# A change to a kernel

A Trainium2 kernel in raw Bass. Each change is traced through the code before it is run; then its result is given, and at the end why.

## The inputs

From the reference program:

~~~python
D_MODEL = 2048
BATCH = 1
SEQ = 256
DEPTH = 1
N_MEM = 256
NORM_EPS = 1e-6
SSD_WIDTH = D_MODEL // 2
SSD_HEAD_DIM = 64
SSD_HEADS = SSD_WIDTH // SSD_HEAD_DIM
SSD_GROUPS = 2
SSD_HEADS_PER_GROUP = SSD_HEADS // SSD_GROUPS
SSD_STATE = 128
SSD_CONV = 4
SSD_CHUNK = 128
SSD_CONV_DIM = SSD_WIDTH + 2 * SSD_GROUPS * SSD_STATE
SSD_IN = SSD_WIDTH + SSD_CONV_DIM + SSD_HEADS
RWKV_WIDTH = D_MODEL - SSD_WIDTH
RWKV_HEAD_DIM = 64
RWKV_HEADS = RWKV_WIDTH // RWKV_HEAD_DIM
RWKV_DECAY_RANK = 96
RWKV_AAA_RANK = 96
RWKV_GATE_RANK = 256
RWKV_IN = 3 * RWKV_WIDTH + RWKV_DECAY_RANK + RWKV_AAA_RANK + RWKV_GATE_RANK
RWKV_LN_EPS = 64e-5
MIX_WIDTH = SSD_WIDTH + RWKV_WIDTH
D_IN = SSD_IN + RWKV_IN
XATTN_HEADS = 4
XATTN_HEAD_DIM = D_MODEL // XATTN_HEADS
D_FF = 4 * D_MODEL
N_Q_HEADS = 16
N_KV_HEADS = 2
HEAD_DIM = 64
Q_PER_KV = N_Q_HEADS // N_KV_HEADS
WINDOW = 128
BLOCK = 128
ATTN_WIDTH = N_Q_HEADS * HEAD_DIM
KV_WIDTH = N_KV_HEADS * HEAD_DIM
SSM_GROUP = 16
def setup_inputs(seed=0):
    out = dict(first_inputs(seed))
    for name, value in second_inputs(seed + 1).items():
        if name != "x":
            out[name + "_2"] = value
    return out
def setup_inputs(seed=0):
    import zlib
    import numpy as np
    out = dict(_drawn_inputs(seed))
    spreads = {}
    factors = {'ssd_conv_b': 5.883,
     'ssd_norm_g': 4.377,
     'rwkv_w2': 6.392,
     'rwkv_a0': 3.647,
     'rwkv_k_k': 4.021,
     'rwkv_k_a': 2.707,
     'rwkv_ln_w': 7.649,
     'rwkv_ln_b': 8.0,
     'norm_x_g': 8.0,
     'norm_mem_g': 8.0,
     'norm_ffn_g': 2.973,
     'attn_norm_g_2': 6.805,
     'b_in_2': 4.392,
     'attn_sinks_2': 17.051,
     'ssm_a_re_2': 64.0,
     'ssm_a_im_2': 30.192,
     'ssm_log_dt_2': 37.48,
     'ssm_b_re_2': 41.376,
     'ssm_b_im_2': 46.216,
     'ssm_c_re_2': 42.456,
     'ssm_c_im_2': 42.584,
     'b_glu_2': 8.0,
     'ffn_norm_g_2': 3.642,
     'conv_b_2': 5.382,
     'final_norm_g_2': 7.755}
    for name, (base, spread) in spreads.items():
        noise = np.random.default_rng([zlib.crc32(name.encode()), seed]).standard_normal(out[name].shape)
        drawn = base * np.exp(spread * noise) if base else spread * noise
        out[name] = __import__('jax').numpy.asarray(drawn.astype(out[name].dtype))
    for name, factor in factors.items():
        out[name] = (out[name] * factor).astype(out[name].dtype)
    return out
~~~

## The kernel

This version passes the check below. Parts that the changes do not touch are left out, as marked.

~~~python
from contextlib import ExitStack
from dataclasses import dataclass
import numpy as np
import concourse.bass as bass
from concourse import mybir
F32 = mybir.dt.float32
F32R = mybir.dt.float32r
I32 = mybir.dt.int32
ACT = mybir.ActivationFunctionType
ALU = mybir.AluOpType
AX = mybir.AxisListType
P = 128
T = 256
D = 2048
KT = D // P
EPS = 1e-6
UNIT = 256
SCRATCH = 1024
BASE = 128 + SCRATCH
LINE = 512
ACT_AT = 160
PART_AT = ACT_AT + 64
CK = 4
RING = 4
RW = 1024 // P
# ... lines 26 to 31 left out
U_TILES = C0 + 2
RANK = 96
DT_ROW = RANK
NH = 16
Q = 128
NCH = T // Q
LEVELS = 7
# ... lines 39 to 44 stand in the diff
FT2 = FF2 // P
ST = 16
QT = ST // 4
# ... lines 48 to 56 left out
def constants():
# ... lines 58 to 62 left out
    parts = [i == j, i < j, i <= j, i > j, i >= 0 * j, (i // 64) == (j // 64), (i // 16) == (j // 16),
# ... lines 64 to 69 left out
        self.at, self.n = {}, 0
    def add(self, name, cols):
        self.at[name] = (self.n, cols)
# ... lines 73 to 138 left out
class Stream:
    def __init__(self, nc, stack, dram):
        self.nc, self.dram = nc, dram
        def sb(name, shape, dt=F32):
            return stack.enter_context(nc.sbuf_tensor(name, shape, dt))
        def sem(name):
            return stack.enter_context(nc.semaphore(name))
        self.x = sb("x", [P, KT, T])
        at = BASE + KT * T * 4
        room = sb("a0_room", [P, (ACT_AT - at) % LINE // 4])
        self.a0 = sb("a0", [P, KT, 2, T], F32R)
# ... lines 150 to 158 left out
        room = sb("stage_room", [P, (ACT_AT - at) % LINE // 4])
        self.acc = stack.enter_context(nc.psum_tensor("acc", [P, 4, 512], F32))
        self.work = stack.enter_context(nc.psum_tensor("work", [P, 4, 512], F32))
        self.s_raw = [sem(f"raw_loaded{i}") for i in range(RING)]
        self.s_hi = sem("high_split")
        self.s_lo = sem("low_split")
# ... lines 165 to 184 left out
    def par(self, name, i=None, n=1):
        at, cols = PARAMS.at[name]
        if i is None:
            return self.prm[:, at:at + cols]
        return self.prm[:, at + i:at + i + n] if isinstance(i, int) else self.prm[:, bass.ds(i + at, n)]
    def gain(self, g, i):
# ... lines 191 to 202 stand in the diff
        room = sb("end_room", [P, (LINE - 128) // 4])
        self.ta = sb("ta", [P, 2, T])
        self.tb = sb("tb", [P, 2, 2, T + 4])
        if not parts:
            return
        self.th = sb("th", [P, 2, 2, T])
        self.tq = sb("tq", [P, 2, T])
    def phase(self, name, w, units, nc_, body, act, kind, **kw):
        ph = Phase(name, self.dram.get(w), units, nc_, body, act, kind, **kw)
        k = KINDS[kind]
        t = self.total
        ph.base = dict(t)
        ph.k = k
# ... lines 216 to 237 left out
    def sp(self, eng, ph, skip=0):
        def step(v, j):
            for k in range(ph.nc):
                c = (v - j) * ph.nc + (j * ph.nc + k)
                if not (isinstance(c, int) and c < skip):
                    self.load(eng, ph, c, j * ph.nc + k)
        self.loop(eng, ph, step)
    def load(self, eng, ph, c, n):
# ... lines 246 to 254 stand in the diff
            def step(v, j, ph=ph, last=last):
                first = emit if ph is phs[0] and isinstance(v, int) else None
                if ph.lead:
# ... lines 258 to 282 left out
    def act_split(self, eng, ph, v, j, emit=None, squares=None):
# ... lines 284 to 290 left out
    def act_chunk(self, eng, ph, v, j, k):
        c0 = ph.base["c"]
        n = j * ph.nc + k
        slot = (c0 + n) % RING
        eng.wait_ge(self.s_raw[slot], (v - j) * ph.nc * (16 // RING) + 16 * ((c0 + n) // RING + 1))
        at_least(eng, self.s_used, (v - j) * ph.nc + (c0 + n - RING + 1))
        eng.activation(self.hi[:, slot, :], self.raw[:, slot, :], ACT.Copy).then_inc(self.s_hi, 1)
# ... lines 298 to 307 left out
    def emit_low(self, eng, ph, pv):
        eng.wait_ge(self.s_ehigh, ph.base["emits"] * KT // 2 + pv + 1)
# ... lines 310 to 313 left out
    def act_finish(self, eng, ph, v, s):
# ... lines 315 to 337 left out
        elif kind == "z":
            eng.activation(pair(ph.out, v, ph.t0), self.tb[:, s, :, 3:3 + T], ACT.Silu).then_inc(done, 1)
# ... lines 340 to 348 left out
    def dve(self, eng, phs, aside=None, at=None, emit=None, last=None, finish=True, beside=None):
        at = at or phs[-1]
        for ph in phs:
# ... lines 352 to 376 left out
    def split_low(self, eng, ph, v, j, k):
        n = j * ph.nc + k
        slot = (ph.base["c"] + n) % RING
        eng.wait_ge(self.s_hi, (v - j) * ph.nc + (ph.base["c"] + n + 1))
        eng.tensor_tensor(self.lo[:, slot, :], self.raw[:, slot, :],
                          self.hi[:, slot, :].bitcast(F32), ALU.subtract).then_inc(self.s_lo, 1)
    def evacuate(self, eng, ph, v, s):
# ... lines 384 to 389 left out
        steps = [0]
        def link(ins):
            steps[0] += 1
            ins.then_inc(self.s_link, 1)
            eng.wait_ge(self.s_link, v * k.links + (b["links"] + steps[0]))
# ... lines 395 to 482 left out
    def gained_low(self, eng, ph, v):
        eng.wait_ge(self.s_ghigh, v + (ph.base["gain"] + 1))
# ... lines 485 to 491 left out
        for ph in phs:
# ... lines 493 to 499 left out
        if ph.kind in ("gained", "sumsq"):
# ... lines 501 to 515 left out
    def pe(self, eng, phs, beside=None):
        for ph in phs:
# ... lines 518 to 524 left out
    def unit(self, eng, ph, v, j, beside=None):
# ... lines 526 to 530 left out
        for k in range(ph.nc):
# ... lines 532 to 534 left out
            slot = (b["c"] + n) % RING
            eng.wait_ge(self.s_lo, (v - j) * ph.nc + (b["c"] + n + 1))
            if isinstance(v, int) and v == 0 and ph.after:
                if self.emitted(ph):
                    eng.wait_ge(self.s_elow, ph.after.base["emits"] * KT // 2 + 2 * (k + 1))
                elif ph.after.kind == "gained":
                    eng.wait_ge(self.s_glow, ph.after.base["gain"] + 2 * (k + 1))
                else:
                    eng.wait_ge(self.s_pool, ph.after.base["pool"] + 2 * (k + 1))
            for t in range(2):
                out = self.acc[:, s, t * T:(t + 1) * T]
                for q in range(CK):
                    kt = CK * k + q
# ... lines 548 to 563 left out
    def sum_squares(self, eng, ph):
        if self.emitted(ph):
            if ph.x_ready:
                ph.x_ready(eng)
            eng.wait_ge(self.s_esq, (ph.after.base["emits"] + 1) * KT // 2)
# ... lines 569 to 574 left out
        eng.wait_ge(self.s_pool, ph.base["pool"])
# ... lines 576 to 583 left out
def semaphores(nc, stack):
    taken = []
    def release():
        nc.clear_and_free_semaphores(taken)
        nc.all_engine_barrier()
    stack.callback(release)
    def sem(name):
        taken.append(nc.alloc_semaphore(name=name))
        return taken[-1]
    return sem
class Link:
    def __init__(self, eng, s):
        self.eng, self.s, self.n = eng, s, 0
# ... lines 597 to 604 left out
def rwkv_prepare(nc, dram, s, u, b, low, lw):
    with ExitStack() as st:
        sem = semaphores(nc, st)
# ... lines 608 to 613 left out
        xs = alloc(nc, st, "xs", [P, 32, 16])
        tmp = alloc(nc, st, "tmp16", [P, 2, 16, 16])
        f1, kk, bb, kr, vt, bt, kt, sfac, xpk, zpk = (b[n] for n in (
# ... lines 617 to 634 left out
        hat, kht, scd, evd, eva, tts = (sem(n) for n in (
            "b_and_k_ready", "k_hat_ready", "blocks_scored", "blocks_by_vector", "blocks_by_scalar", "hats_turned"))
        slot = lambda psum, i: psum[:, i // 2, (i % 2) * T:(i % 2 + 1) * T]
# ... lines 638 to 645 left out
        with nc.Block() as block:
            @block.tensor
            def _(eng):
# ... lines 649 to 679 left out
                for c, bank in enumerate((s.work, s.acc)):
# ... lines 681 to 689 left out
                    ins.then_inc(scd, 1)
# ... lines 691 to 699 left out
            def _(eng):
# ... lines 701 to 716 left out
                eng.activation(f2[:], f1[:], ACT.Exp, scale=E_HALF).then_inc(ps, 1)
                eng.wait_ge(ps, 1)
                eng.activation(f1[:], f1[:], ACT.Exp, scale=-E_HALF)
                eng.activation(sfac[:], karg[:], ACT.Exp, scale=-E_HALF).then_inc(ex, 1)
# ... lines 721 to 723 left out
                for c in range(NCH):
                    eng.wait_ge(scd, c + 1)
# ... lines 726 to 730 left out
            def _(eng):
# ... lines 732 to 779 left out
                eng.tensor_tensor(v, v, s.acc[:].rearrange("p a b -> p (a b)"), ALU.mult).then_inc(bvr, 1)
                eng.tensor_tensor(chunks(k), chunks(k), f2[:, :, 1:Q + 1], ALU.mult).then_inc(kht, 1)
                for c in range(NCH):
                    eng.wait_ge(scd, c + 1)
# ... lines 784 to 806 left out
def rwkv_chunks(nc, dram, s, u, b, low, lw):
    FIRST = 4
    NL = LEVELS - FIRST
    with ExitStack() as st:
        sem = semaphores(nc, st)
# ... lines 812 to 815 left out
        sp = b["f1"][:].rearrange("p a q -> p (a q)")[:, 0:RW * P].rearrange("p (j h n) -> p j h n", h=2, n=64)
        bb, kr, vt, bt, kt, sfac, xpk, zpk = (b[n] for n in ("bb", "kr", "vt", "bt", "kt", "sfac", "xpk", "zpk"))
# ... lines 818 to 834 left out
        with nc.Block() as block:
            @block.sync
            def _(eng):
                eng.dma_start(low[:], dram["g2"]).then_inc(lw, 16)
            @block.gpsimd
            def _(eng):
                for m in range(4):
                    for gi in range(2):
                        it = 2 * m + gi
                        at_least(eng, ur, it - 1)
                        one, mask = block_diagonal(zpk, it)
                        eng.tensor_tensor(split(zm[:, gi]), one, mask, ALU.mult).then_inc(zz, 1)
                    for q in range(FIRST, LEVELS - 1):
                        for gi in range(2):
                            it = 2 * m + gi
                            n = NL * 2 * m + 2 * (q - FIRST) + gi
                            if q == FIRST:
                                eng.wait_ge(mk, 2 * it + 1)
                            at_least(eng, pr, n - 1)
                            eng.tensor_tensor(lt[:, gi], ab[:, gi, :, 0, :], tops(f"lev{q}"), ALU.mult).then_inc(ltr, 1)
            @block.vector
            def _(eng):
                eng.memset(sp, 0.0).then_inc(sw, 1)
# ... lines 858 to 899 left out
            def _(eng):
# ... lines 901 to 928 left out
            def _(eng):
                for m in range(4):
# ... lines 931 to 997 left out
                    for gi in range(2):
# ... lines 999 to 1009 left out
                        if c == 0:
                            for j, hh, h in heads(it):
                                hd = 2 * j + hh
                                out = banks[gi][64 * hh:64 * hh + 64, 2, 64 * (h % 2):64 * (h % 2) + 64]
                                cols = slice(64 * hd, 64 * hd + 64)
# ... lines 1015 to 1024 stand in the diff
        flat = lambda t: t.rearrange("p a t -> p (a t)")
        y, bonus = u[:, R0:R0 + RW, :], u[:, V0:V0 + RW, :]
        bones = s.const("half_ones")
        ms, md, sq, vs, ro, iv, vb, gs, fin, hi, lk = (sem(n) for n in (
            "mean_sums", "centred", "centred_squared", "variance_sums",
            "deviation_ready", "deviation_inverse", "deviation_back", "gate_product", "mixed", "mixed_high",
# ... lines 1031 to 1036 stand in the diff
                    eng.matmul(s.work[:, q, :], bones, flat(y)[:, 512 * q:512 * q + 512],
                               start=True, stop=True).then_inc(ms, 1)
                for j in range(RW):
                    eng.wait_ge(sq, j // 2 + 1)
                    ins = eng.matmul(s.acc[0:16, 0, 0:T], s.const("sel")[:, 16 * j:16 * j + 16], kk[:, j, :],
                                     start=j == 0, stop=j == RW - 1)
                ins.then_inc(vs, 1)
                eng.wait_ge(lw, 48)
# ... lines 1045 to 1057 left out
            def _(eng):
                for q in range(4):
                    cols = slice(512 * q, 512 * q + 512)
                    eng.wait_ge(md, q + 1)
                    eng.activation(flat(kk[:])[:, cols], flat(yv[:])[:, cols], ACT.Square).then_inc(sq, 1)
                eng.wait_ge(vs, 1)
                eng.activation(inv[:], s.acc[0:16, 0, 0:T], ACT.Sqrt, scale=1.0 / 64,
                               bias=s.eps[0:16, 1:2]).then_inc(ro, 1)
                for h in range(2):
                    eng.wait_ge(fin, h + 1)
                    eng.activation(s.a0[:, RW + 4 * h:RW + 4 * h + 4, 0, :], yv[:, 4 * h:4 * h + 4, :],
                                   ACT.Copy).then_inc(hi, 1)
            @block.vector
            def _(eng):
# ... lines 1072 to 1093 left out
                                      s.work[:, 2 * h:2 * h + 2, :].rearrange("p a b -> p (a b)"),
                                      ALU.mult).then_inc(fin, 1)
                for h in range(2):
# ... lines 1097 to 1111 stand in the diff
        dtt, da, ax, ex, rz, z2, pl = (alloc(nc, st, n, [P, NCH, NH]) for n in (
            "dtt", "da", "ax", "ex", "rz", "z2", "pl"))
        ea = alloc(nc, st, "ea", [P, NH])
        dec = alloc(nc, st, "dec", [P, NH])
        self.s, self.wr = s, wr
        xdt = u[:, 2 * RW:3 * RW, :].rearrange("p a t -> p (a t)").rearrange("p (c n) -> p c n", c=NCH)
# ... lines 1118 to 1134 left out
        self.low = sem("ssd_low")
# ... lines 1136 to 1207 left out
        def scalar(eng):
# ... lines 1209 to 1241 left out
            for g in range(2):
                eng.wait_ge(outr, 3 + g)
                eng.activation(s.a0[:, 4 * g:4 * g + 4, 0, :], ys[:, 4 * g:4 * g + 4, :], ACT.Copy).then_inc(hir, 1)
# ... lines 1245 to 1251 left out
        def vector(eng):
# ... lines 1253 to 1258 left out
            raw = s.work[:, 0, 0:2 * P].rearrange("p (c n) -> p c n", c=NCH)[:, :, DT_ROW:DT_ROW + NH]
# ... lines 1260 to 1337 left out
            for g in range(2):
# ... lines 1339 to 1341 left out
                eng.tensor_tensor(s.a0[:, h, 1, :], ys[:, h, :], s.a0[:, h, 0, :].bitcast(F32),
                                  ALU.subtract).then_inc(self.low, 1)
        self.tensor, self.scalar, self.pool, self.vector = tensor, scalar, pool, vector
class MemoryNorm:
    def __init__(self, dram, s, vx, kx, scan, sem):
        self.dram, self.s, self.scan = dram, s, scan
# ... lines 1348 to 1354 left out
    def sp(self, eng, q):
        if q == 0:
            eng.wait_ge(self.scan.low, 2)
        n = KT * T // 4
        eng.dma_start(self.flat[:, q * n:(q + 1) * n], self.dram["mem"][:, q * n:(q + 1) * n]).then_inc(self.loaded[q], 16)
# ... lines 1360 to 1364 left out
    def act(self, eng, v):
        s = self.s
        if v in (0, 1):
            for q in (2 * v, 2 * v + 1):
                eng.wait_ge(self.loaded[q], 16)
                eng.activation(self.sq[:, 4 * q:4 * q + 4, :], self.mem[:, 4 * q:4 * q + 4, :],
                               ACT.Square).then_inc(self.squared, 1)
        if v == 4:
            eng.wait_ge(self.summed, 1)
            eng.activation(self.root, s.work[:, 0, 0:T], ACT.Sqrt, scale=1.0 / D, bias=s.eps[:, 0:1]).then_inc(self.rooted, 1)
        if v in (6, 7):
            for kt in range(KT // 2 * (v - 6), KT // 2 * (v - 5)):
                if kt % 4 == 0:
                    eng.wait_ge(self.scaled, kt // 4 + 1)
                ins = eng.activation(s.a0[:, kt, 0, :], self.mem[:, kt, :], ACT.Copy, scale=s.par("norm_mem_g", kt))
            ins.then_inc(self.high, 1)
    def dve(self, eng, v):
# ... lines 1382 to 1390 left out
        if v in (6, 7):
            eng.wait_ge(self.high, v - 5)
            for kt in range(KT // 2 * (v - 6), KT // 2 * (v - 5)):
                ins = eng.scalar_tensor_tensor(out=s.a0[:, kt, 1, :], in0=self.mem[:, kt, :],
                                               scalar=s.par("norm_mem_g", kt), in1=s.a0[:, kt, 0, :].bitcast(F32),
                                               op0=ALU.mult, op1=ALU.subtract)
            ins.then_inc(self.low, 1)
    def pool(self, eng):
        linked = Link(eng, self.link)
        eng.wait_ge(self.squared, 4)
# ... lines 1401 to 1414 stand in the diff
                h, t = i // 2, i % 2
                for d in range(4):
                    ins = eng.matmul(bank(i)[:, 0:T], qx[:, 4 * h + d, t * P:(t + 1) * P], kx[:, 4 * h + d, :],
                                     start=d == 0, stop=d == 3)
                ins.then_inc(scd, 1)
# ... lines 1420 to 1440 left out
        def _(eng):
            for i in range(8):
                eng.wait_ge(mxd, i + 1)
                eng.activation(pe_[:, i, :], bank(i)[:, 0:T], ACT.Exp, bias=mx[:, i:i + 1], scale=scale,
                               accum_out=sm[:, i:i + 1]).then_inc(exd, 1)
            for h in range(XH):
                eng.wait_ge(trd, h + 1)
                eng.activation(pt[:, h].rearrange("p m q -> p (m q)"), bank(h), ACT.Copy).then_inc(cpd, 1)
            for n in range(8):
                eng.wait_ge(pvd, n + 1)
                eng.activation(a1[:, 2 * n:2 * n + 2, 0, :], bank(4 + n % 4).rearrange("p (a t) -> p a t", a=2),
                               ACT.Copy).then_inc(hid, 1)
        @block.vector
        def _(eng):
            link = Link(eng, lk)
            for i in range(8):
                eng.wait_ge(scd, i + 1)
                link(eng.tensor_reduce(mx[:, i:i + 1], bank(i)[:, 0:T], AX.X, ALU.max))
                eng.tensor_scalar(mx[:, i:i + 1], mx[:, i:i + 1], -scale, None, ALU.mult).then_inc(mxd, 1)
            for i in range(8):
                eng.wait_ge(exd, i + 1)
                link(eng.reciprocal(sm[:, i:i + 1], sm[:, i:i + 1]))
                eng.tensor_scalar(pe_[:, i, :], pe_[:, i, :], sm[:, i:i + 1], None, ALU.mult).then_inc(nrd, 1)
            for n in range(8):
                eng.wait_ge(hid, n + 1)
                eng.tensor_tensor(a1[:, 2 * n:2 * n + 2, 1, :], bank(4 + n % 4).rearrange("p (a t) -> p a t", a=2),
                                  a1[:, 2 * n:2 * n + 2, 0, :].bitcast(F32), ALU.subtract).then_inc(lod, 1)
def stream_block(nc, s, phs):
    with nc.Block() as block:
        @block.sync
        def _(eng):
            for ph in phs:
                s.sp(eng, ph)
        @block.scalar
        def _(eng):
            s.act(eng, phs)
        @block.vector
        def _(eng):
            s.dve(eng, phs)
        @block.gpsimd
        def _(eng):
            s.pool(eng, phs)
# ... lines 1483 to 1492 stand in the diff
        a1 = alloc(nc, st, "a1", [P, KT, 2, T], F32R)
        with ExitStack() as qkv:
            qx, kx = (alloc(nc, qkv, n, [P, KT, T]) for n in ("qx", "kx"))
# ... lines 1496 to 1502 stand in the diff
                memory = MemoryNorm(dram, s, vx, kx, scan, sem)
                k = s.phase("wk", "wk", 8, 4, 2, s.a0, "plain", out=kx, ready=lambda eng: eng.wait_ge(memory.low, 2))
                v = s.phase("wv", "wv", 8, 4, 2, s.a0, "tok", out=vx)
                phs = [ws, q, k, v]
# ... lines 1507 to 1513 stand in the diff
                                memory.sp(eng, c - 4)
                        s.sp(eng, ws, skip=8)
                        for ph in phs[1:]:
                            s.sp(eng, ph)
                    @block.scalar
                    def _(eng):
                        scan.scalar(eng)
                        s.act(eng, phs, beside=(q, memory.act))
                    @block.vector
                    def _(eng):
                        scan.vector(eng)
                        s.dve(eng, phs, last=wr, beside=(q, memory.dve))
                    @block.gpsimd
                    def _(eng):
                        scan.pool(eng)
                        s.pool(eng, [ws])
                        memory.pool(eng)
                    @block.tensor
                    def _(eng):
                        for n in range(wr.units):
                            s.unit(eng, wr, n, n, beside=scan.tensor)
                        s.pe(eng, phs, beside=(q, memory.pe))
            with ExitStack() as xs:
# ... lines 1537 to 1544 stand in the diff
        sm, rt, rs, nm = (sem(g + n) for n in ("_sum", "_root", "_rstd", "_normed"))
        @block.tensor
        def _(eng):
            for t in range(2):
                ins = eng.matmul(s.work[:, 3, 0:T], s.const("ones"), s.sq[:, t, :], start=t == 0, stop=t == 1)
            ins.then_inc(sm, 1)
        @block.scalar
        def _(eng):
            eng.wait_ge(sm, 1)
            eng.activation(s.root[:], s.work[:, 3, 0:T], ACT.Sqrt, scale=1.0 / D, bias=s.eps[:, 0:1]).then_inc(rt, 1)
        @block.vector
        def _(eng):
            eng.wait_ge(rt, 1)
            eng.reciprocal(s.rstd[:], s.root[:]).then_inc(rs, 1)
            eng.wait_ge(rs, 1)
            for kt in range(KT):
                eng.scalar_tensor_tensor(out=s.x[:, kt, :], in0=s.x[:, kt, :], scalar=s.par(g, kt), in1=s.rstd[:],
                                         op0=ALU.mult, op1=ALU.mult).then_inc(nm, 1)
        if out_dram is not None:
            @block.sync
            def _(eng):
                for q in range(4):
                    eng.wait_ge(nm, 4 * q + 4)
                    eng.dma_start(out_dram[:, 1024 * q:1024 * q + 1024],
                                  s.x[:, 4 * q:4 * q + 4, :].rearrange("p a t -> p (a t)")).then_inc(rs, 16)
                eng.wait_ge(rs, 65)
# ... lines 1571 to 1586 left out
        eng.scalar_tensor_tensor(out=s.x[:, kt, :], in0=s.x[:, kt, :], scalar=s.par(g, kt), in1=self.first,
                                 op0=ALU.mult, op1=ALU.mult)
class StateTables:
    def __init__(self, nc, dram, s, stack, states, sem):
        self.dram, self.s, self.states = dram, s, states
# ... lines 1592 to 1604 left out
    def sp_inputs(self, eng):
        for n, d in (("c_re", self.cr), ("c_im", self.ci)):
            eng.dma_start(d[:], self.dram[n]).then_inc(self.loaded, 16)
    def sp_store(self, eng, half):
        eng.wait_ge(self.built, half + 1)
        for i in range(2):
            eng.dma_start(self.states[2 * half + i], self.tab[:, i, :]).then_inc(self.stored, 16)
    def stores_done(self, eng):
        eng.wait_ge(self.stored, 64)
    def act_steps(self, eng):
        eng.activation(self.dt[:], self.s.par("ldt"), ACT.Exp).then_inc(self.steps, 1)
    def act_waves(self, eng):
# ... lines 1617 to 1620 left out
    def dve_inverse(self, eng):
        eng.wait_ge(self.angles, 1)
        eng.reciprocal(self.den[:], self.den[:]).then_inc(self.inverse, 1)
    def pool_angles(self, eng):
# ... lines 1625 to 1638 left out
        eng.wait_ge(self.steps, 1)
# ... lines 1640 to 1679 left out
    def pool_tables(self, eng, half):
# ... lines 1681 to 1683 left out
        for i in range(2):
# ... lines 1685 to 1702 left out
            for k, src in enumerate((self.gr, self.gi)):
                for b in range(QT):
                    for g in range(2):
                        rows, at = slice(64 * g, 64 * g + 64), 32 * b + 16 * g
                        ins = eng.tensor_copy(placed[rows, k, b, at:at + 16], src[rows, QT * q + b, :])
                if i == 0 or k == 0:
# ... lines 1709 to 1719 stand in the diff
        self.s, self.ua, self.ah, self.pa = s, ua, ah, pa
        flat = tab[:].rearrange("p a b -> p (a b)")
        self.sc = [flat[:, 2048 * g:2048 * g + 2048] for g in range(3)]
        self.kz = keys.rearrange("p (g h) t -> p g h t", g=2)
        self.vtk = s.root[:].rearrange("p (m d) -> p m d", m=2)
        self.pt = probs.rearrange("p (a b) t -> p a (b t)", a=2)
# ... lines 1726 to 1743 left out
    def pe(self, eng, c):
# ... lines 1745 to 1766 left out
        if c == 19:
            eng.wait_ge(self.copied, 8)
            eng.wait_ge(self.low, 1)
# ... lines 1770 to 1772 left out
        if c == 22:
            eng.wait_ge(self.copied, 12)
            eng.wait_ge(self.low, 2)
            self.outputs(eng, 3)
    def turn_values(self, eng):
        s = self.s
        eng.wait_ge(s.s_evac, self.pa.base["evac"] + V2 // 2 + 1)
# ... lines 1780 to 1809 left out
    def outputs(self, eng, i):
        g = (0, 0, 1, 2)[i]
        n, hs, w = self.heads(g)
        pt = self.pt[:, g % 2]
# ... lines 1814 to 1866 left out
    def copy_probs(self, eng, g, b):
# ... lines 1868 to 1871 left out
        eng.activation(self.pt[:, g % 2, 512 * b:512 * b + 512], src, ACT.Copy).then_inc(self.copied, 1)
# ... lines 1873 to 1909 left out
    def place_keys(self, eng):
        eng.wait_ge(self.zeroed, 1)
        eng.wait_ge(self.s.s_evac, self.pa.base["evac"] + K2 // 2 + 1)
# ... lines 1913 to 1953 left out
    def output_low(self, eng, i):
        eng.wait_ge(self.high, i + 1)
        eng.tensor_tensor(self.of_output(i, 1), self.out_bank(i).rearrange("p (a q) -> p a q", a=4),
                          self.of_output(i, 0).bitcast(F32), ALU.subtract).then_inc(self.low, 1)
class StateSpace:
    LEAD = 4
    EACH = 9
    def __init__(self, dram, s, ua, pa, gates, window, states, tab, xr, xi, bq, sem):
        self.dram, self.s, self.ua, self.pa, self.gates, self.window = dram, s, ua, pa, gates, window
        self.states, self.tab, self.xrs, self.xis, self.bq = states, tab, xr, xi, bq
# ... lines 1964 to 1966 left out
        (self.lk, self.bu, self.bu_read, self.made, self.summed, self.mixed, self.gelu, self.high,
         self.low) = (sem("space_" + n) for n in (
# ... lines 1969 to 1974 left out
    def load_inputs(self, eng, q):
# ... lines 1976 to 1979 left out
        eng.dma_start(self.bq[q % 2], self.dram["b5"][q]).then_inc(self.inputs_in[q % 2], 16)
    def load_tables(self, eng, q):
# ... lines 1982 to 1985 left out
        eng.dma_start(self.tab[:, q % 2, :], self.states[q]).then_inc(self.tables_in[q % 2], 16)
    def sp(self, eng, c):
        if c == 1:
            self.load_tables(eng, 0)
            self.load_tables(eng, 1)
        if c == 10:
            self.load_inputs(eng, 2)
        if c == 20:
            self.load_inputs(eng, 3)
        if c == 21:
            self.load_tables(eng, 2)
        if c == 30:
            self.load_tables(eng, 3)
    def pe(self, eng, c):
        if c == 0:
            eng.wait_ge(self.window.copied, 12)
            eng.wait_ge(self.s.s_evac, self.pa.base["evac"] + self.pa.units)
# ... lines 2003 to 2022 left out
    def outputs(self, eng, q):
        eng.wait_ge(self.made, q + 1)
        if q < 2:
            eng.wait_ge(self.window.low, q + 3)
# ... lines 2027 to 2033 left out
    def act_last(self, eng):
# ... lines 2035 to 2038 left out
        eng.wait_ge(s.s_used, self.gates.base["c"] + self.gates.units * self.gates.nc)
        eng.wait_ge(self.gelu, 4)
        eng.activation(s.a0[:, 0:4, 0, :], ua[:, S2:S2 + 4, :], ACT.Copy).then_inc(self.high, 1)
    def dve_last(self, eng):
# ... lines 2043 to 2045 left out
        eng.tensor_tensor(s.a0[:, 0:4, 1, :], self.ua[:, S2:S2 + 4, :], s.a0[:, 0:4, 0, :].bitcast(F32),
                          ALU.subtract).then_inc(self.low, 1)
    def output(self, eng, q):
        eng.wait_ge(self.summed, q + 1)
        eng.scalar_tensor_tensor(out=self.ua[:, S2 + q, :], in0=self.ua[:, S2 + q, :], scalar=self.s.par("d2", q),
                                 in1=self.ybank(q), op0=ALU.mult, op1=ALU.add).then_inc(self.mixed, 1)
    def dve(self, eng, previous):
# ... lines 2053 to 2071 left out
        for _ in range(self.LEAD):
            one()
        for q in range(4):
# ... lines 2075 to 2078 left out
            for p in range(2):
# ... lines 2080 to 2115 left out
                        self.output(eng, q - 1)
                else:
                    ins.then_inc(self.made, 1)
# ... lines 2119 to 2129 stand in the diff
        slp = alloc(nc, st, "slp", [P, 2 * NH])[:, 0:NH]
        small = [alloc(nc, st, n, [P, 2, NH]) for n in ("mxs", "nmx")]
        ah = alloc(nc, st, "ah", [P, KT // 2, 2, T], F32R)
        ua = alloc(nc, st, "ua", [P, GA2, T])
        with ExitStack() as early:
            tab = alloc(nc, early, "s_tab", [P, 2, S5_COLS])
# ... lines 2136 to 2142 stand in the diff
                         after=fo if q == 0 else None, sum_after=q == 0)
            if q < 3:
                down = s.phase("ffn2", "ffn2", 8, 4, 2, a1, "acc", w0=32 * q, after=up)
            else:
                down = s.phase("ffn2", "ffn2", 8, 4, 2, a1, "gained", out=s.a0, w0=32 * q, after=up, g=s.gg[:],
# ... lines 2148 to 2154 left out
        pa = s.phase("in_a", "w_in_2", GA2 // 2, 4, 2, s.a0, "bias", out=ua, g="b_in", after=ffn[-1], sum_after=True,
                     double=norm)
        w0, raw = 4 * GA2 // 2, 6
# ... lines 2158 to 2160 left out
        window = WindowAttention(s, ua, ah, pa, tab, xr[0], ub[:, KT:2 * KT, :], small, slp, sem)
        space = StateSpace(dram, s, ua, pa, ps, window, states, tab, xr, xi, bq, sem)
        ba = s.phase("br_attn", "br_attn", 4, 2, 2, ah, "br_attn", out=ub,
                     ready=lambda eng: eng.wait_ge(window.low, 4))
        g1 = s.phase("glu_g", "glu", 2, 1, 4, s.a0, "glu_gate", out=gl, g="b_glu", g0=4,
                     ready=lambda eng: eng.wait_ge(space.low, 1))
        g2 = s.phase("glu_v", "glu", 2, 1, 4, s.a0, "glu_val", out=s.a0, t0=4, src=gl, w0=2)
        bb = s.phase("br_attn", "br_attn", 4, 2, 2, ah, "br_attn", out=ub, t0=8, w0=8)
        bs = s.phase("br_ssm", "br_ssm", 8, 1, 8, s.a0[:, 4:8], "br_ssm", out=a2, src=ub, g0=KT, after=g2, lead=True)
        wo = s.phase("w_out_2", "w_out_2", 8, 4, 2, a2, "gained", out=s.a0, g="ffn2_g", after=bs)
        phs = [ba, g1, g2, bb, bs, wo]
        for q, t0 in enumerate((0, KT, 2 * KT)):
            n = min(KT, FT2 - t0)
            gate = s.phase("gate", "up_gate", n // 2, 4, 2, s.a0, "gate", out=ub, g="c2", g0=3 * t0, p0=t0,
                           taps=3, w0=2 * t0, after=wo if q == 0 else None, sum_after=q == 0)
            val = s.phase("val", "up_val", n // 2, 4, 2, s.a0, "val", out=a2, src=ub, w0=2 * t0)
# ... lines 2177 to 2189 stand in the diff
                        tables.sp_store(eng, 1)
                s.sp(eng, pa)
                tables.stores_done(eng)
                for c in range(pw.units * pw.nc):
                    s.load(eng, pw, c, c)
# ... lines 2195 to 2197 left out
                for c in range(ps.units * ps.nc):
                    s.load(eng, ps, c, c)
                    space.sp(eng, c)
                for ph in phs:
# ... lines 2202 to 2209 stand in the diff
                for v in range(ps.units):
                    s.act_split(eng, ps, v, v)
                    if 2 * v < raw:
                        eng.wait_ge(s.s_free, pw.base["u"] + 2 * v + 2)
                        for i in range(4 * v, 4 * v + 4):
                            eng.activation(ub[:, i, :], ub[:, i, :], ACT.Sigmoid, bias=s.par("b_in", GA2 + i))
                    if v:
                        s.act_finish(eng, ps, v - 1, (ps.base["u"] + v - 1) % 2)
# ... lines 2218 to 2224 stand in the diff
                    v, k = divmod(c, 4)
                    s.split_low(eng, pw, v, v, k)
                    if k == 3 and v:
                        s.evacuate(eng, pw, v - 1, (pw.base["u"] + v - 1) % 2)
                    elif k == 3:
                        s.evacuate(eng, pa, pa.units - 1, (pw.base["u"] - 1) % 2)
                    window.dve(eng, c)
                    if c < KT:
                        norm.apply(eng, "final1_g", c)
                space.dve(eng, pw)
                s.dve(eng, phs, aside=space.dve_last, at=ba, last=ps)
            @block.gpsimd
            def _(eng):
                eng.tensor_tensor(s.gg[:], s.par("final1_g"), s.par("norm2_g"), ALU.mult)
                tables.pool_angles(eng)
                s.pool(eng, ffn[0:2])
                tables.pool_factors(eng)
                tables.pool_tables(eng, 0)
                s.pool(eng, ffn[2:6])
                tables.pool_tables(eng, 1)
                s.pool(eng, ffn[6:])
                tables.stores_done(eng)
                window.pool(eng)
                s.pool(eng, phs)
            @block.tensor
            def _(eng):
                s.pe(eng, ffn + [pa])
                for v in range(pw.units):
                    s.unit(eng, pw, v, v, beside=window.pe)
                for v in range(ps.units):
                    s.unit(eng, ps, v, v, beside=space.pe)
                space.outputs(eng, 3)
                s.pe(eng, phs)
    final_norm(nc, s, "final2_g", out_dram)
def build(nc, dram, out_dram):
    with ExitStack() as whole:
        s = Stream(nc, whole, dram)
        s_load = [whole.enter_context(nc.semaphore(f"inputs_loaded{i}")) for i in range(4)]
# ... lines 2263 to 2272 stand in the diff
    eng.memset(s.eps[:, 0:1], EPS)
    eng.memset(s.eps[:, 1:2], RWKV_EPS)
    eng.memset(s.tb[:], 0.0).then_inc(s_zero, 1)
def mixers(nc, dram, s, s_load, s_prm, s_const, s_zero):
    with ExitStack() as st:
        u = alloc(nc, st, "u", [P, U_TILES, T])
        low = alloc(nc, st, "low", [P, 2, 1024])
        lw = semaphores(nc, st)("low_rank_loaded")
        with ExitStack() as rg:
            s.ring(rg, "_in")
            def loaded(eng, pv):
                if pv % 2 == 0:
                    eng.wait_ge(s_load[pv // 2], 16)
            emit = s.phase("emit", "", KT // 2, 0, 2, None, "emit", out=s.a0, g="norm_mix_g", src=loaded,
                           squares=u[:, 2 * KT:3 * KT, :])
            rw = s.phase("rwkv_in", "w_in", RWKV_TILES // 2, 4, 2, s.a0, "rwkv", out=u, after=emit,
                           sum_after=True, x_ready=lambda eng: eng.wait_ge(s_const, 16))
# ... lines 2290 to 2293 left out
            with nc.Block() as block:
                @block.sync
                def _(eng):
                    n = KT * T // 4
                    flat = s.x[:].rearrange("p a b -> p (a b)")
                    eng.dma_start(s.prm[:], dram["prm"]).then_inc(s_prm, 16)
                    for c in range(RING):
                        eng.dma_start(flat[:, c * n:(c + 1) * n], dram["x"][:, c * n:(c + 1) * n]).then_inc(s_load[c], 16)
                        s.load(eng, rw, c, c)
                    eng.dma_start(s.consts[:], dram["consts"]).then_inc(s_const, 16)
                    s.sp(eng, rw, skip=RING)
                    s.sp(eng, z)
                    s.sp(eng, conv)
                    eng.dma_start(low[:, 0, :], dram["w2"]).then_inc(lw, 16)
                    eng.dma_start(low[:, 1, :], dram["a2"]).then_inc(lw, 16)
                @block.scalar
                def _(eng):
                    eng.wait_ge(s_zero, 1)
                    eng.activation(s.eps[:, 2:3], s.eps[:, 0:1], ACT.Copy)
                    eng.wait_ge(s_prm, 16)
                    s.act(eng, phs, emit=emit)
                @block.vector
                def _(eng):
                    zero_pads(eng, s, s_zero)
                    eng.wait_ge(s_zero, 1)
                    eng.wait_ge(s_prm, 16)
                    s.dve(eng, phs, emit=emit)
# ... lines 2321 to 2328 stand in the diff
        a.reshape(rows // (CK * P), CK, P, cols // UNIT, UNIT).transpose(3, 0, 2, 1, 4)
        .reshape(-1, P, CK * UNIT))
def columns(v):
# ... lines 2332 to 2335 left out
def lay_out(i):
# ... lines 2337 to 2354 left out
    def states(a):
# ... lines 2356 to 2409 left out
def kernel(**inputs):
# ... lines 2411 to 2414 left out
    dram = {n: nc.dram_tensor("in_" + n, a.shape, F32, kind="ExternalInput").ap() for n, a in arrays.items()}
    out = nc.dram_tensor("out_dram", (P, KT * T), F32, kind="ExternalOutput").ap()
# ... lines 2417 to 2420 left out
~~~

## The check

Each version is built for the chip and then run in the instruction-level simulator with its race detector on. The run must end, and the outputs must be finite and agree with the reference within bounds. A version can fail by a data race, a semaphore race, a deadlock, NaN or inf, wrong values, a read of memory that it has not written, or a refusal by the build. The simulator fills memory that was never written with NaN and refuses most reads of bytes that still belong to an earlier tile.

## Change 1, to the kernel above

~~~diff
--- before.py
+++ after.py
@@ -39,6 +39,7 @@
 E_HALF = float(np.exp(-0.5))
 RWKV_EPS = 64e-5
 XH, XD = 4, 512
+NEXT_RING = 21504
 Q2, K2, V2, S2, GA2, GS2 = 0, 8, 9, 10, 14, 30
 U2_TILES = 46
 FF2 = 5632
@@ -191,12 +192,13 @@
         if isinstance(g, str):
             return self.par(g, i)
         return g[:, i:i + 1] if isinstance(i, int) else g[:, bass.ds(i, 1)]
-    def ring(self, stack, tag, parts=True):
+    def ring(self, stack, tag, parts=True, raw=None):
         nc = self.nc
         def sb(name, shape, dt=F32):
             return stack.enter_context(nc.sbuf_tensor(name + tag, shape, dt))
+        place = sb("raw", [P, RING, CK * UNIT])
+        self.raw = place if raw is None else raw
         room = sb("ring_room", [P, (PART_AT - ACT_AT) // 4])
-        self.raw = sb("raw", [P, RING, CK * UNIT])
         self.hi = sb("hi", [P, RING, CK * UNIT], F32R)
         room = sb("low_room", [P, 128 // 4])
         self.lo = sb("lo", [P, RING, CK * UNIT], F32R)
@@ -246,9 +248,11 @@
         slot = (ph.base["c"] + n) % RING
         at_least(eng, self.s_lo, c + (ph.base["c"] - RING + 1))
         eng.dma_start(self.raw[:, slot, :], ph.w[c + ph.w0]).then_inc(self.s_raw[slot], 16)
-    def prefetch(self, eng, ph):
+    def prefetch(self, eng, ph, raw):
+        eng.wait_ge(self.s_lo, ph.base["c"])
         for c in range(RING):
-            self.load(eng, ph, c, c)
+            slot = (ph.base["c"] + c) % RING
+            eng.dma_start(raw[:, slot, :], ph.w[c + ph.w0]).then_inc(self.s_raw[slot], 16)
     def act(self, eng, phs, aside=None, emit=None, at=None, last=None, finish=True, beside=None):
         at = at or phs[-1]
         for ph in phs:
@@ -1015,10 +1019,12 @@
                                 eng.matmul(out, bt[:, cols], us[:, gi, column(h):column(h) + 64], start=True, stop=False)
                                 ins = eng.matmul(out, kt[:, cols], vt[:, 0, cols], start=False, stop=True)
                             ins.then_inc(sr, 1)
-def rwkv_output(nc, s, u, b, low, lw):
+def rwkv_output(nc, s, u, b, low, lw, wr):
     with ExitStack() as st:
         sem = semaphores(nc, st)
         g2 = low
+        room = alloc(nc, st, "next_room", [P, (NEXT_RING - U_TILES * T - 2 * 1024 - 16 * (Q + 1) - 2 * RW * T)])
+        raw = alloc(nc, st, "next_raw", [P, RING, CK * UNIT])
         yv = alloc(nc, st, "yv", [P, RW, T])
         inv = alloc(nc, st, "yinv", [16, T])
         kk = b["kk"]
@@ -1031,6 +1037,9 @@
             "vector_link_o"))
         slot = lambda psum, i: psum[:, i // 2, (i % 2) * T:(i % 2 + 1) * T]
         with nc.Block() as block:
+            @block.sync
+            def _(eng):
+                s.prefetch(eng, wr, raw)
             @block.tensor
             def _(eng):
                 for q in range(4):
@@ -1097,15 +1106,20 @@
                     eng.wait_ge(hi, h + 1)
                     eng.tensor_tensor(s.a0[:, RW + 4 * h:RW + 4 * h + 4, 1, :], yv[:, 4 * h:4 * h + 4, :],
                                       s.a0[:, RW + 4 * h:RW + 4 * h + 4, 0, :].bitcast(F32), ALU.subtract)
+    return raw
 def rwkv(nc, dram, s, u, low, lw):
+    wr = s.phase("w_out_r", "w_out_r", 8, 2, 2, s.a0[:, 8:16], "acc")
     with ExitStack() as st:
         b = {n: alloc(nc, st, n, shape) for n, shape in (
-            ("f1", [P, 2 * RW, Q + 1]), ("kk", [P, RW, T]), ("bb", [P, RW, T]),
-            ("kr", [P, RW, NCH, 2, Q]), ("vt", [P, NCH, 1024]), ("bt", [P, 1024]), ("kt", [P, 1024]),
-            ("sfac", [P, RW]), ("xpk", [P, 16 * 32]), ("zpk", [P, 16 * 32]))}
-        rwkv_prepare(nc, dram, s, u, b, low, lw)
-        rwkv_chunks(nc, dram, s, u, b, low, lw)
-        rwkv_output(nc, s, u, b, low, lw)
+            ("f1", [P, 2 * RW, Q + 1]), ("kk", [P, RW, T]), ("bb", [P, RW, T]))}
+        with ExitStack() as early:
+            b.update({n: alloc(nc, early, n, shape) for n, shape in (
+                ("kr", [P, RW, NCH, 2, Q]), ("vt", [P, NCH, 1024]), ("bt", [P, 1024]), ("kt", [P, 1024]),
+                ("sfac", [P, RW]), ("xpk", [P, 16 * 32]), ("zpk", [P, 16 * 32]))})
+            rwkv_prepare(nc, dram, s, u, b, low, lw)
+            rwkv_chunks(nc, dram, s, u, b, low, lw)
+        raw = rwkv_output(nc, s, u, b, low, lw, wr)
+    return wr, raw
 class ChunkedScan:
     LEAD = 4
     def __init__(self, nc, st, s, u, sem, wr):
@@ -1401,14 +1415,19 @@
         for n in (8, 4, 2):
             linked(eng.tensor_tensor(self.sq[:, 0:n, :], self.sq[:, 0:n, :], self.sq[:, n:2 * n, :], ALU.add))
         eng.tensor_tensor(self.sq[:, 0, :], self.sq[:, 0, :], self.sq[:, 1, :], ALU.add).then_inc(self.added, 1)
-def cross_attention(nc, s, qx, kx, vx, pe_, pt, stats, a1, sem):
+def cross_attention(nc, s, qx, kx, vx, pe_, pt, stats, a1, sem, fo):
     scale = XD ** -0.5
     mx, sm = stats[:, 0:8], stats[:, 8:16]
     (scd, mxd, exd, nrd, trd, cpd, pvd, hid, lod, lk) = (sem(n) for n in (
         "scores", "maxima", "exps", "probs_normed", "probs_turned", "probs_copied", "outputs",
         "outputs_high", "outputs_low", "vector_link_x"))
     bank = lambda i: (s.work if i < 4 else s.acc)[:, i % 4, :]
+    raw = qx[:].rearrange("p (r a) t -> p r (a t)", r=RING)
     with nc.Block() as block:
+        @block.sync
+        def _(eng):
+            eng.wait_ge(scd, 8)
+            s.prefetch(eng, fo, raw)
         @block.tensor
         def _(eng):
             for i in range(8):
@@ -1483,10 +1502,9 @@
         @block.tensor
         def _(eng):
             s.pe(eng, phs)
-def attentions(nc, dram, s, u):
+def attentions(nc, dram, s, u, wr, raw):
     with ExitStack() as st:
         sem = semaphores(nc, st)
-        wr = s.phase("w_out_r", "w_out_r", 8, 2, 2, s.a0[:, 8:16], "acc")
         with ExitStack() as early:
             place = alloc(nc, early, "u_place", [P, U_TILES, T])
             scan = ChunkedScan(nc, early, s, u, sem, wr)
@@ -1496,7 +1514,8 @@
             vx = alloc(nc, qkv, "vx", [P, 2, D])
             with ExitStack() as rg:
                 room = alloc(nc, rg, "scan_room", [P, 2 * LINE])
-                s.ring(rg, "_x")
+                s.ring(rg, "_x", raw=raw)
+                assert 4 * NEXT_RING == 4 * (KT * 2 * T + 3 * KT * T + 2 * LINE)
                 ws = s.phase("w_out_s", "w_out_s", 8, 2, 4, s.a0, "gained", out=a1, g="norm_x_g",
                              ready=lambda eng: eng.wait_ge(scan.low, 2))
                 q = s.phase("wq", "wq", 8, 4, 8, a1, "scaled", out=qx, after=ws, sum_after=True)
@@ -1507,7 +1526,7 @@
                 with nc.Block() as block:
                     @block.sync
                     def _(eng):
-                        s.sp(eng, wr)
+                        s.sp(eng, wr, skip=RING)
                         for c in range(8):
                             s.load(eng, ws, c, c)
                             if c >= 4:
@@ -1537,8 +1556,9 @@
                 pe_ = alloc(nc, xs, "probs", [P, 8, T])
                 pt = alloc(nc, xs, "probs_t", [P, XH, 2, T])
                 stats = alloc(nc, xs, "stats", [P, 16])
-                cross_attention(nc, s, qx, kx, vx, pe_, pt, stats, a1, semaphores(nc, xs))
-    return a1
+                fo = s.phase("wo", "wo", 8, 4, 2, a1, "gained", out=s.a0, g="norm_ffn_g")
+                cross_attention(nc, s, qx, kx, vx, pe_, pt, stats, a1, semaphores(nc, xs), fo)
+    return a1, fo, qx[:].rearrange("p (r a) t -> p r (a t)", r=RING)
 def final_norm(nc, s, g, out_dram=None):
     with ExitStack() as st, nc.Block() as block:
         sem = semaphores(nc, st)
@@ -1709,11 +1729,6 @@
                     link(ins)
         ins.then_inc(self.built, 1)
         eng.wait_ge(self.built, half + 1)
-def clear_pads(nc, s):
-    with nc.Block() as block:
-        @block.vector
-        def _(eng):
-            eng.memset(s.tb[:], 0.0)
 class WindowAttention:
     BANKS = 4
     def __init__(self, s, ua, ah, pa, tab, keys, probs, small, slp, sem):
@@ -2119,11 +2134,11 @@
                     eng.wait_ge(self.made, q + 1)
         while done[0] < chunks:
             one()
-def feed_forwards(nc, dram, s, a1, out_dram, states):
+def feed_forwards(nc, dram, s, a1, fo, raw, out_dram, states):
     with ExitStack() as st:
         sem = semaphores(nc, st)
         ub = alloc(nc, st, "ub", [P, 2 * KT, T])
-        s.ring(st, "_2")
+        s.ring(st, "_2", raw=raw)
         with ExitStack() as early:
             tables = StateTables(nc, dram, s, early, states, sem)
             s.tq2 = alloc(nc, early, "tq2", [P, 2, T])
@@ -2136,7 +2151,6 @@
             reals = alloc(nc, early, "s_xr", [P, 2, QT, T])
             small += [alloc(nc, early, n, [P, 2, NH]) for n in ("smw", "skw")]
         a2 = alloc(nc, st, "a2", [P, KT, 2, T], F32R)
-        fo = s.phase("wo", "wo", 8, 4, 2, a1, "gained", out=s.a0, g="norm_ffn_g")
         ffn = [fo]
         for q in range(4):
             up = s.phase("ffn1", "ffn1", 8, 4, 2, s.a0, "relu2", out=a1, w0=32 * q,
@@ -2177,13 +2191,20 @@
             down = s.phase("down", "down", 8, n // 4, 4 if n % 16 else 2, a2, "sumsq" if q == 2 else "acc",
                            w0=32 * q, after=val)
             phs += [gate, val, down]
-        clear_pads(nc, s)
+        cleared = sem("pads_cleared")
+        def steps(eng, v):
+            if v == 0:
+                tables.act_steps(eng)
+        def clear_pads(eng, v):
+            if v == 0:
+                eng.memset(s.tb[:], 0.0).then_inc(cleared, 1)
+                eng.wait_ge(cleared, 1)
         with nc.Block() as block:
             @block.sync
             def _(eng):
                 tables.sp_inputs(eng)
                 for ph in ffn:
-                    s.sp(eng, ph)
+                    s.sp(eng, ph, skip=RING if ph is fo else 0)
                     if ph is ffn[3]:
                         tables.sp_store(eng, 0)
                     if ph is ffn[7]:
@@ -2202,8 +2223,7 @@
                     s.sp(eng, ph)
             @block.scalar
             def _(eng):
-                tables.act_steps(eng)
-                s.act(eng, ffn + [pa], aside=tables.act_waves, at=ffn[1], finish=False)
+                s.act(eng, ffn + [pa], aside=tables.act_waves, at=ffn[1], finish=False, beside=(fo, steps))
                 for c in range(pw.units * pw.nc):
                     s.act_chunk(eng, pw, c // 4, c // 4, c % 4)
                     window.act(eng, c)
@@ -2218,7 +2238,7 @@
                 s.act(eng, phs, aside=space.act_last, at=ba, last=ps)
             @block.vector
             def _(eng):
-                s.dve(eng, ffn, aside=tables.dve_inverse, at=ffn[1], finish=False)
+                s.dve(eng, ffn, aside=tables.dve_inverse, at=ffn[1], finish=False, beside=(fo, clear_pads))
                 tables.stores_done(eng)
                 s.dve(eng, [pa], last=ffn[-1], finish=False)
                 for c in range(pw.units * pw.nc):
@@ -2263,10 +2283,10 @@
         s_const = whole.enter_context(nc.semaphore("constants_loaded"))
         s_prm = whole.enter_context(nc.semaphore("parameters_loaded"))
         s_zero = whole.enter_context(nc.semaphore("pads_zeroed"))
-        u = mixers(nc, dram, s, s_load, s_prm, s_const, s_zero)
+        u, wr, raw = mixers(nc, dram, s, s_load, s_prm, s_const, s_zero)
         states = nc.dram_tensor("state_tables", (4, P, S5_COLS), F32, kind="Internal").ap()
-        a1 = attentions(nc, dram, s, u)
-        feed_forwards(nc, dram, s, a1, out_dram, states)
+        a1, fo, raw = attentions(nc, dram, s, u, wr, raw)
+        feed_forwards(nc, dram, s, a1, fo, raw, out_dram, states)
 def alloc(nc, stack, name, shape, dt=F32):
     return stack.enter_context(nc.sbuf_tensor(name, shape, dt))
 def zero_pads(eng, s, s_zero):
@@ -2321,8 +2341,8 @@
                 @block.tensor
                 def _(eng):
                     s.pe(eng, phs)
-        rwkv(nc, dram, s, u, low, lw)
-    return u
+        wr, raw = rwkv(nc, dram, s, u, low, lw)
+    return u, wr, raw
 def tiled(a):
     rows, cols = a.shape
     return np.ascontiguousarray(
~~~

### Trace

1. Hunks in order.
   - `NEXT_RING = 21504` is a new constant, counted in 4-byte words.
   - `ring` takes `raw=None`, allocates `raw` before `ring_room`, and may point `self.raw` at a given view.
   - `prefetch` waits on `s_lo`, then issues RING loads into a given buffer on `s_raw[slot]`.
   - `rwkv_output` gains `next_room`, `next_raw` and a sync program, and returns `raw`.
   - `rwkv` creates `wr` early and closes kr, vt, bt, kt, sfac, xpk and zpk before the output step.
   - `cross_attention` views qx as `raw` and prefetches `fo` after `scd` 8.
   - `attentions` uses `skip=RING` for `wr` and creates `fo`.
   - The `clear_pads` block goes; its memset and `act_steps` move into `beside` hooks of `fo`.
   - The callers pass `wr`, `fo` and `raw` along.

2. Is `next_raw` really where ring `_x` puts its own raw? In `attentions`, `early` closes before `a1`, so a1 starts where u started. a1 is 16·2·256 = 8192 words, qx and kx take 8192, vx takes 4096 and `scan_room` 1024. The sum is 21504, and `raw_x` now comes first in the ring, so it starts at word 21504. On the other side the order is u, low (2048), f1 (16·129 = 2064), kk and bb (4096), then `next_room`, whose size is NEXT_RING minus exactly these. `next_raw` therefore starts at 21504 too. The assert compares 86016 with 86016 and holds.

3. Can `next_room` be zero or negative? It is 21504 − 8208 − 256·U_TILES = 13296 − 256·U_TILES. The emit phase uses `u[:, 2 * KT:3 * KT, :]`, so U_TILES is at least 48. The stream has 28 RWKV tiles (3520/128 rounded up), 8 z tiles and 12 conv tiles, which is 48, with dt sharing a rank tile through `DT_ROW = RANK`. The room is then 1008 words. Up to 51 tiles would still be positive.

4. Space in `rwkv_output`: with 48 tiles, raw ends at 25600 words, yv at 27648 and inv at 27904. The old layout had the 9224 words of kr to zpk before yv and reached about 32000, so the new peak is lower.

5. Does `next_raw` land on data still in use? Words 21504 to 25599 overlap the kr/vt area. Its users are `rwkv_prepare` and `rwkv_chunks`, both finished: each closes its Block, and `release` ends in `nc.all_engine_barrier()`. The printed lines of `rwkv_output` take only `b["kk"]` of the dictionary. Lines 1045 to 1057 and 1072 to 1093 are left out and cannot be judged.

6. Prefetch of `wr`, by numbers. `wr.base["c"]` is the count of chunks already planned, call it B. The wait `s_lo >= B` means that every older chunk has been split, hence that ScalarE has passed every older `s_raw` wait. Chunk c goes to slot (B+c)%4 with +16, one DMA per slot. `act_chunk` waits for 16·((B+n)//4+1), met by exactly that DMA. No slot holds two DMAs in flight, which matters because the Trainium skill's DMA page says that two in flight on one semaphore can fill each other's count. Chunk 4 comes from `load`, which waits for `s_lo >= B+1`, so slot B%4 has been split by then.

7. Are the loads doubled or lost? `s.sp(eng, wr, skip=RING)` skips only where c is an int. `wr` has nc 2 and body 2, so chunks 0 to 3 are units 0 and 1, one body. `ws` already skips 8 = 4 units with body 4, and `rw` skips 4 = 1 unit with body 2. `fo` has nc 4 and body 2, so skip 4 is unit 0. If the first body is unrolled with ints, as those precedents need, all four skips work. `self.loop` itself is left out.

8. Does a prefetch still in flight cross a semaphore clear? The clears cover only semaphores taken through `semaphores(...)`. `s_raw` and `s_lo` come from `sem` in Stream, for the whole kernel. `lw` has its waiter `eng.wait_ge(lw, 48)` before release.

9. Who writes words 21504 to 25599 between the prefetch and its use? The scan's buffers start after `u_place`. Ring `_x` already lived beside the scan in one Block, with raw 64 bytes higher. Whether the scan ends in those last 64 bytes depends on lines left out; `scan_room` is 4096 bytes placed as a margin. The views handed on after their scope closes resemble u, used under `u_place`, and a1, used under `ub`.

10. Phase bases: `wr` moves ahead of the rwkv blocks, and no printed line there creates a phase. `fo` is created after `v` and before anything in `feed_forwards`. The order stays mixers, wr, ws, q, k, v, fo, so bases are unchanged.

11. qx as raw for `fo`: qx is [128,16,256]; `(r a) t` with r=4 gives [128,4,1024], 4096 words, one ring. In `feed_forwards` ub takes 8192 words, so `raw_2` starts at word 8192, where qx starts after a1. Moving raw before `ring_room` makes this exact.

12. Is qx free at the prefetch? Its readers are the score matmuls, i = 0 to 7, each ending in `.then_inc(scd, 1)`. `scd >= 8` follows the last matmul, and the skill's TensorE page says that MATMULs complete in program order. probs, pt and stats lie after vx, so nothing else writes there.

13. Removed block: its barrier ordered the tb memset before everything. Now VectorE does the memset at v 0 of `fo` and waits for `cleared` 1. Printed evacuations trail by one unit, so the first evacuation comes later on the same engine, and ScalarE reads tb only after evacuated data. The pads stay zero for `gate`. Earlier users of those bytes are behind the barriers of `attentions`.

14. `act_steps` moves behind unit 0 of `fo`. GpSimd stands in `pool_angles` at `eng.wait_ge(self.steps, 1)` until then. Does unit 0 need GpSimd? `fo` has no `after`, so the `s_pool` wait in `unit` is not reached; chunks 0 to 3 are prefetched. ScalarE gets through, steps rises, angles follow, and `dve_inverse` comes only at `ffn[1]`. No cycle.

15. What if v is a run-time value in the hooks? `fo` has 8 units and body 2, whereas the earlier hook sat on q with 8 units and body 8, all ints. `if v == 0` on an expression may not be decided as it is on an int. `unit` guards with `isinstance(v, int)`; the hooks do not. The lines that call `beside`, 258 to 282 and 352 to 376, are left out, so this cannot be settled. A true test would repeat a zeroing of tb or the exp, with surplus increments.

16. Weighing. Addresses, slots, counts and ordering close on printed lines. The riskiest new access is the DMA into qx, closed by `eng.wait_ge(scd, 8)`; next is `next_raw` over the old kr area, closed by the barrier after `rwkv_chunks`. The open point is the hooks' `v == 0`. The forecast is a pass.

Verdict before the run: it passes the check (chance of passing: 76 in 100).

### Result

The version passed the check. It also gave the right result on a Trainium2 chip.

## Why change 1 passed

A near version read memory that it had not written, or went out of bounds:

~~~text
RuntimeError: Attempt to read data for sbuf tensor raw_x (id: 86) accessed memory that's potentially conflicting with
  - next_raw (line 2289, 
~~~

From that version to this one:

~~~diff
--- before.py
+++ after.py
@@ -193,9 +193,10 @@
             return self.par(g, i)
         return g[:, i:i + 1] if isinstance(i, int) else g[:, bass.ds(i, 1)]
-    def ring(self, stack, tag, parts=True):
+    def ring(self, stack, tag, parts=True, raw=None):
         nc = self.nc
         def sb(name, shape, dt=F32):
             return stack.enter_context(nc.sbuf_tensor(name + tag, shape, dt))
-        self.raw = sb("raw", [P, RING, CK * UNIT])
+        place = sb("raw", [P, RING, CK * UNIT])
+        self.raw = place if raw is None else raw
         room = sb("ring_room", [P, (PART_AT - ACT_AT) // 4])
         self.hi = sb("hi", [P, RING, CK * UNIT], F32R)
@@ -1106,4 +1107,5 @@
                     eng.tensor_tensor(s.a0[:, RW + 4 * h:RW + 4 * h + 4, 1, :], yv[:, 4 * h:4 * h + 4, :],
                                       s.a0[:, RW + 4 * h:RW + 4 * h + 4, 0, :].bitcast(F32), ALU.subtract)
+    return raw
 def rwkv(nc, dram, s, u, low, lw):
     wr = s.phase("w_out_r", "w_out_r", 8, 2, 2, s.a0[:, 8:16], "acc")
@@ -1117,6 +1119,6 @@
             rwkv_prepare(nc, dram, s, u, b, low, lw)
             rwkv_chunks(nc, dram, s, u, b, low, lw)
-        rwkv_output(nc, s, u, b, low, lw, wr)
-    return wr
+        raw = rwkv_output(nc, s, u, b, low, lw, wr)
+    return wr, raw
 class ChunkedScan:
     LEAD = 4
@@ -1501,5 +1503,5 @@
         def _(eng):
             s.pe(eng, phs)
-def attentions(nc, dram, s, u, wr):
+def attentions(nc, dram, s, u, wr, raw):
     with ExitStack() as st:
         sem = semaphores(nc, st)
@@ -1513,5 +1515,5 @@
             with ExitStack() as rg:
                 room = alloc(nc, rg, "scan_room", [P, 2 * LINE])
-                s.ring(rg, "_x")
+                s.ring(rg, "_x", raw=raw)
                 assert 4 * NEXT_RING == 4 * (KT * 2 * T + 3 * KT * T + 2 * LINE)
                 ws = s.phase("w_out_s", "w_out_s", 8, 2, 4, s.a0, "gained", out=a1, g="norm_x_g",
@@ -1557,5 +1559,5 @@
                 fo = s.phase("wo", "wo", 8, 4, 2, a1, "gained", out=s.a0, g="norm_ffn_g")
                 cross_attention(nc, s, qx, kx, vx, pe_, pt, stats, a1, semaphores(nc, xs), fo)
-    return a1, fo
+    return a1, fo, qx[:].rearrange("p (r a) t -> p r (a t)", r=RING)
 def final_norm(nc, s, g, out_dram=None):
     with ExitStack() as st, nc.Block() as block:
@@ -2133,9 +2135,9 @@
         while done[0] < chunks:
             one()
-def feed_forwards(nc, dram, s, a1, fo, out_dram, states):
+def feed_forwards(nc, dram, s, a1, fo, raw, out_dram, states):
     with ExitStack() as st:
         sem = semaphores(nc, st)
         ub = alloc(nc, st, "ub", [P, 2 * KT, T])
-        s.ring(st, "_2")
+        s.ring(st, "_2", raw=raw)
         with ExitStack() as early:
             tables = StateTables(nc, dram, s, early, states, sem)
@@ -2282,8 +2284,8 @@
         s_prm = whole.enter_context(nc.semaphore("parameters_loaded"))
         s_zero = whole.enter_context(nc.semaphore("pads_zeroed"))
-        u, wr = mixers(nc, dram, s, s_load, s_prm, s_const, s_zero)
+        u, wr, raw = mixers(nc, dram, s, s_load, s_prm, s_const, s_zero)
         states = nc.dram_tensor("state_tables", (4, P, S5_COLS), F32, kind="Internal").ap()
-        a1, fo = attentions(nc, dram, s, u, wr)
-        feed_forwards(nc, dram, s, a1, fo, out_dram, states)
+        a1, fo, raw = attentions(nc, dram, s, u, wr, raw)
+        feed_forwards(nc, dram, s, a1, fo, raw, out_dram, states)
 def alloc(nc, stack, name, shape, dt=F32):
     return stack.enter_context(nc.sbuf_tensor(name, shape, dt))
@@ -2340,6 +2342,6 @@
                 def _(eng):
                     s.pe(eng, phs)
-        wr = rwkv(nc, dram, s, u, low, lw)
-    return u, wr
+        wr, raw = rwkv(nc, dram, s, u, low, lw)
+    return u, wr, raw
 def tiled(a):
     rows, cols = a.shape
~~~

The most delicate point is the name under which prefetched bytes are read. `s.prefetch(eng, wr, raw)` writes them through `next_raw`, whose scope closes before ring `_x` is allocated over the same place (both start at word 21504). `act_chunk` and `split_low` then read `self.raw`.

The near version had the unconditional `self.raw = sb("raw", ...)`, so its reads went through `raw_x`. The simulator refused: "Attempt to read data for sbuf tensor raw_x ... potentially conflicting with - next_raw". The reading instruction is not printed; likely it is the first `act_chunk` of `wr`.

Where a `raw` is given, this version allocates `place` only to reserve the bytes, and `self.raw = place if raw is None else raw` reads through the tensor that was written. `return raw`, the calls that pass it on and `s.ring(rg, "_x", raw=raw)` carry it there. `attentions` likewise returns the `qx` view, which reaches `s.ring(st, "_2", raw=raw)`. A read through `raw_2` after a prefetch into `qx` is not run, since the near version stopped earlier.

The rule, from the check and the message, is that, for most reads in the simulator, SBUF bytes last written under one tensor may not be read under another. Equal addresses do not satisfy it. They matter separately: `place` must cover `next_raw`, which the equality of 86016 with 86016 supports.

The trace in hindsight. The recounts hold: 8192 + 8192 + 4096 + 1024 = 21504, room 13296 − 12288 = 1008, old tail 9224, raw at word 8192 for `fo`.

Steps 2, 11 and 12 close addresses and order. The name is only brushed: step 1 notes that `self.raw` may point at a given view, and step 9 likens it to `u` and `a1`. No step tests what a read as `raw_x` would do, and step 16 calls the DMA into `qx` the riskiest access. So the outcome was reached without the deciding reason.

Steps 7, 9 and 15 lean on left-out lines (`self.loop`, the scan's extent, the callers of `beside`). The pass settles them for the simulator as far as they could fail the check. The `U_TILES` count of 48 in step 3 is inferred from the reference sizes.

To carry over. When a load is moved ahead of the allocation of its buffer, so that it fills the same bytes under an earlier tensor, check that every later read goes through that earlier tensor's view, besides checking that the two addresses agree.
